# A change to a kernel

A Trainium2 kernel in Tile. Each change is traced through the code before it is run; then its result is given, and at the end why.

## The inputs

From the reference program:

~~~python
D_MODEL = 2048
BATCH = 1
SEQ = 256
DEPTH = 2
N_MIXERS = 4
HEAD_DIM = 128
N_SB_HEADS = D_MODEL // HEAD_DIM
N_FOX_HEADS = D_MODEL // HEAD_DIM
SWA_HEAD_DIM = 64
N_SWA_HEADS = D_MODEL // SWA_HEAD_DIM
N_SWA_KV_HEADS = N_SWA_HEADS // 8
WINDOW = 128
MLA_HEADS = D_MODEL // 128
Q_LORA = D_MODEL // 4
KV_LORA = D_MODEL // 8
QK_NOPE = 128
QK_ROPE = 64
V_HEAD = 128
ROPE_THETA = 10000.0
MEM_LEN = 256
MEM_HEADS = 4
MEM_HEAD_DIM = 128
D_FF = ((8 * D_MODEL // 3 + 255) // 256) * 256
CONV_WIDTH = 3
NUM_BUCKETS = 32
MAX_DISTANCE = 128
Q_BLOCK = 128
EPS = 1e-6
SB_W = N_SB_HEADS * HEAD_DIM
FOX_W = N_FOX_HEADS * HEAD_DIM
SWA_W = N_SWA_HEADS * SWA_HEAD_DIM
SWA_KV_W = N_SWA_KV_HEADS * SWA_HEAD_DIM
MLA_W = MLA_HEADS * V_HEAD
MEM_W = MEM_HEADS * MEM_HEAD_DIM
kernel_name = 'hybrid_interleaved_sb_fox_swa_mla'
~~~

The reference program's inputs, by name, type and shape:

~~~text
x: float32 [1, 256, 2048]
mem: float32 [1, 256, 2048]
positions: int32 [1, 256]
rel_bias: float32 [32, 32]
attn_norm: float32 [2, 2048]
mem_norm: float32 [2, 2048]
w_mem_kv: float32 [2, 2048, 1024]
ffn_norm: float32 [2, 2048]
ffn_w_up: float32 [2, 2048, 11264]
ffn_conv_w: float32 [2, 3, 11264]
ffn_conv_b: float32 [2, 11264]
ffn_w_down: float32 [2, 5632, 2048]
final_norm: float32 [2048]
sb_w_in: float32 [1, 2048, 6656]
sb_w_out: float32 [1, 2560, 2048]
fox_w_in: float32 [1, 2048, 6672]
fox_b_f: float32 [1, 16]
fox_w_out: float32 [1, 2560, 2048]
swa_w_in: float32 [0, 2048, 3072]
swa_sinks: float32 [0, 32]
swa_w_out: float32 [0, 2560, 2048]
mla_w_in: float32 [0, 2048, 1344]
mla_q_norm: float32 [0, 512]
mla_w_uq: float32 [0, 512, 3072]
mla_kv_norm: float32 [0, 256]
mla_w_ukv: float32 [0, 256, 4096]
mla_w_out: float32 [0, 2560, 2048]
~~~

## The kernel

This version passes the check below. Parts that the changes do not touch are left out, as marked.

~~~python
from contextlib import ExitStack
import concourse.bass as bass
import concourse.tile as tile
from concourse import mybir
from concourse._compat import with_exitstack
F32 = mybir.dt.float32
F32R = mybir.dt.float32r
BF16 = mybir.dt.bfloat16
AF = mybir.ActivationFunctionType
ALU = mybir.AluOpType
AX = mybir.AxisListType
P = 128
T = 256
HD = 128
MH = 4
EPS = 1e-6
SCALE = HD ** -0.5
NEG = -1e30
CW = 1024
SPARE = 7
AHEAD = 2
SHIFT = 16
RAW = 7
def thirds(nf):
    a = (nf + 2) // 3
    b = (nf - a + 1) // 2
    return [a, b, nf - a - b]
class Nothing:
    def __getattr__(self, name):
        return self
    def __call__(self, *args, **kwargs):
        return self
    def __getitem__(self, key):
        return self
class Ordered:
    def __init__(self, tc, engine):
        self.tc, self.engine, self.last = tc, engine, None
    def __getattr__(self, name):
        op = getattr(self.engine, name)
        def issue(*args, **kwargs):
            r = op(*args, **kwargs)
            if self.last is not None:
                self.tc.add_manual_dep(r.ins, self.last,
                                       mybir.DependencyInfo(mybir.DependencyClass.NoSync,
                                                            mybir.DependencyReason.DATA), reason="order")
            self.last = r.ins.name
            return r
        return issue
class Late:
    def __init__(self, trunk, items, lo, hi):
        self.trunk, self.items, self.lo, self.hi = trunk, items, lo, hi
    def __len__(self):
        return self.hi - self.lo
    def __iter__(self):
        for i in range(self.lo, self.hi):
            self.trunk.need(self.items, i + 1)
            yield self.items[i]
class Trunk:
    def __init__(self, ctx, tc, a, out, chunks):
        self.a, self.out = a, out
        self.KT = a["xT"].shape[1]
        self.NH = a["wq0"].shape[0]
        self.NF = a["wg0"].shape[0]
        self.chunks, self.moving, self.dry = (*chunks, False) if chunks is not None else ([], set(), True)
        if self.dry:
            no = Nothing()
            self.sp = self.act = self.dve = self.pool = self.pe = no
            self.cp = self.rawp = self.wp = self.padp = self.bigp = self.slots = no
            self.pairp = self.vp = self.sm = self.rp = self.acc = self.zp = self.misc = no
        else:
            nc = tc.nc
            self.sp, self.act, self.dve, self.pool, self.pe = (
                Ordered(tc, e) for e in (nc.sync, nc.scalar, nc.vector, nc.gpsimd, nc.tensor))
            pool = lambda n, b, **k: ctx.enter_context(tc.tile_pool(name=n, bufs=b, **k))
            psum = dict(space=bass.MemoryType.PSUM)
            self.padp = pool("pad", 1)
            self.bigp = pool("big", 1)
            self.wp = pool("w", 1)
            self.slots = pool("slots", MH + max(self.NH, self.KT) + SPARE)
            self.vp = pool("v", 1)
            self.pairp = pool("pair", 3)
            self.rawp = pool("raw", RAW)
            self.cp = pool("const", 1)
            self.sm = pool("small", 2)
            self.rp = pool("rp", 2)
            self.acc = pool("acc", 4, **psum)
# ... lines 87 to 90 left out
        self.chunk = self.loaded = self.copied = 0
        self.raws, self.ws, self.subs = {}, {}, []
    def nm(self, s):
        self.n += 1
        return f"{s}_{self.n}"
    def slot(self, dt=F32R, n=2 * T):
        return self.slots.tile([P, 2 * T], dt, tag="slot", name=self.nm("s"))[:, :n]
    def pair(self, dt=F32):
        return self.pairp.tile([P, 2, 384], dt, tag="pair", name=self.nm("p"))
    def small(self, tag, shape):
        return self.sm.tile(shape, F32, tag=tag, name=self.nm(tag))
    def acc_bank(self):
        return self.acc.tile([P, 2 * T], F32, tag="acc", name=self.nm("acc"))
    def misc_bank(self):
        return self.misc.tile([P, 2 * T], F32, tag="misc", name=self.nm("misc"))
    def pair_bank(self):
        return self.zp.tile([P, 2, 2 * T], F32, tag="zp", name=self.nm("zp"))
    def load(self, name, shape):
        t = self.cp.tile(shape, F32, tag=name, name=name)
        self.act.dma_start(t, self.a[name])
        return t
    def filled(self, name, value, n=P):
        t = self.cp.tile([P, n], F32, tag=name, name=name)
        self.pool.memset(t, value)
        return t
    def triangle(self, name, dt, op, inside, outside, cm, step, blocks=(0,)):
        n = (blocks[-1] + 1) * P
        t = self.slot(F32, n)
        self.pool.memset(t, inside)
        for b in blocks:
            d = t[:, b * P:(b + 1) * P]
            self.pool.affine_select(out=d, in_=d, compare_op=op, fill=outside, base=0, pattern=[[step, P]],
                                    channel_multiplier=cm)
        r = self.cp.tile([P, n], dt, tag=name, name=name)
        self.dve.tensor_copy(r, t)
        return r
    def consts(self):
        self.gains = self.load("gains", [P, 7, self.KT])
        self.mhalf = self.filled("mhalf", -0.5, 2)
        warm = self.small("ms", [P, 2])
        self.act.copy(warm, self.mhalf)
        self.ones = self.filled("ones", 1.0)
        self.ident = self.filled("ident", 0.0)
        self.pool.affine_select(out=self.ident, in_=self.ident, compare_op=ALU.not_equal, fill=1.0, base=0,
                                pattern=[[-1, P]], channel_multiplier=1)
    def late_consts(self):
        cp = self.cp
        self.cw = self.load("convw", [P, 2, 3, 2 * self.NF])
        self.cb = self.load("convb", [P, 2, 2 * self.NF])
        self.bf = self.load("bf", [P, P])
        self.identb = cp.tile([P, P], BF16, tag="identb", name="identb")
        self.dve.tensor_copy(self.identb, self.ident)
        self.negones = cp.tile([P, P], F32R, tag="negones", name="negones")
        self.dve.tensor_scalar(out=self.negones, in0=self.ones, scalar1=-1.0, scalar2=None, op0=ALU.mult)
        yield
        self.negL = self.triangle("negL", F32R, ALU.is_ge, -1.0, 0.0, 1, -1)
        yield
        self.mcausal = self.triangle("mcausal", BF16, ALU.is_ge, 0.0, NEG, 1, -1, (0, 1))
        yield
        self.U = self.triangle("U", F32, ALU.is_ge, 1.0, 0.0, -1, 1)
        self.fsum = cp.tile([P, P], F32, tag="fsum", name="fsum")
        self.pool.memset(self.fsum, 0.0)
        for r in range(0, 6 * self.NH, self.NH):
            for i in range(2):
                d = self.fsum[:, r:r + self.NH]
                self.pool.affine_select(out=d, in_=d, compare_op=ALU.not_equal, fill=1.0, base=-i * self.NH,
                                        pattern=[[-1, self.NH]], channel_multiplier=1)
        yield 3
        heads, self.gate_rows = [], []
        for i, name in enumerate(("queries", "keys")):
            t = cp.tile([P, self.NH], F32, tag=name, name=name)
            self.pool.memset(t, 0.0)
            for b in (0, 32, 64):
                self.pool.affine_select(out=t, in_=t, compare_op=ALU.not_equal, fill=1.0, base=-b - i * self.NH,
                                        pattern=[[-1, self.NH]], channel_multiplier=1)
            heads.append(t)
        yield 2
        for t, name in zip(heads, ("in_queries", "in_keys")):
            r = cp.tile([P, 1], F32, tag=name, name=name)
            self.dve.tensor_reduce(out=r, in_=t, axis=AX.X, op=ALU.add)
            self.gate_rows.append(r)
        self.head_rows = cp.tile([P, self.NH], F32, tag="head_rows", name="head_rows")
        self.dve.tensor_tensor(out=self.head_rows, in0=heads[0], in1=heads[1], op=ALU.add)
    def spawn(self, gen, delay=-1):
        self.bg.append([0, gen])
        if delay < 0:
            self.step(self.bg[-1])
        else:
            self.bg[-1][0] = delay
    def step(self, job):
        try:
            job[0] += next(job[1]) or 0
        except StopIteration:
            self.bg.remove(job)
    def tick(self):
        for job in list(self.bg):
            if job[0] > 0:
                job[0] -= 1
            else:
                self.step(job)
        for sub in self.subs:
            sub()
        self.subs = []
    def need(self, res, n):
        while len(res) < n:
            self.tick()
    def drain(self):
        while self.bg:
            self.tick()
    def load_chunk(self, i, pieces=1):
        src = self.chunks[i]
        n = src.shape[-1]
        raw = self.rawp.tile([P, CW], F32, tag="raw", name=self.nm("raw"))[:, :n]
        for j in range(pieces):
            s = slice(j * n // pieces, (j + 1) * n // pieces)
            self.sp.dma_start(raw[:, s], src[:, s])
        self.raws[i] = raw
    def weight(self, name, i):
        return self.wp.tile([P, CW + (SHIFT if name == "wl" else 0)], F32R, tag=f"{name}{i % (AHEAD + 1)}",
                            name=self.nm(name))
    def shift(self, i):
        return 0 if i in self.moving else SHIFT
    def split_pieces(self, i, pieces):
        raw = self.raws.pop(i)
        n = raw.shape[-1]
        wh, wl = self.weight("wh", i)[:, :n], self.weight("wl", i)[:, self.shift(i):self.shift(i) + n]
        self.ws[i] = (wh, wl)
        for j in range(pieces):
            s = slice(j * n // pieces, (j + 1) * n // pieces)
            self.act.copy(wh[:, s], raw[:, s])
            yield lambda s=s: self.dve.tensor_tensor(out=wl[:, s], in0=raw[:, s], in1=wh[:, s].bitcast(F32),
                                                     op=ALU.subtract)
    def split_chunk(self, i):
        self.subs.extend(self.split_pieces(i, 1))
    def stream(self, src, moving=False):
        if self.dry:
            if moving:
                self.moving.add(len(self.chunks))
            self.chunks.append(src)
            return Nothing(), Nothing()
        i = self.chunk
        self.chunk += 1
        last = len(self.chunks)
        last_load = min(i + AHEAD + RAW, self.loaded + 2, last)
        while self.loaded < last_load:
            self.load_chunk(self.loaded)
            self.loaded += 1
        while self.copied < min(i + AHEAD + 1, last):
            self.split_chunk(self.copied)
            self.copied += 1
        return self.ws.pop(i)
    def mm(self, out, l, r, start=False, stop=False):
        self.pe.matmul(out, l, r, start=start, stop=stop, skip_group_check=True)
    def mm3(self, out, lh, ll, rh, rl, start, stop):
        self.mm(out, lh, rh, start, False)
        self.mm(out, lh, rl, False, False)
        self.mm(out, ll, rh, False, stop)
    def colmm(self, ps, w, c0, acts, start, stop):
        wh, wl = w
        for i, x in enumerate(acts):
            s = slice((c0 + i) * P, (c0 + i + 1) * P)
            last = stop and i == len(acts) - 1
            self.mm(ps, wh[:, s], x, start and i == 0, last)
            self.mm(ps[:, :T], wl[:, s], x[:, :T], False, last)
            if i % 4 == 3 or i == len(acts) - 1:
                self.tick()
    def col_job(self, src, acts):
        per = CW // P
        for c in range(0, len(acts), per):
            part = acts[c:c + per]
            w = self.stream(src[:, c * P:(c + len(part)) * P])
            if c == 0:
                ps = self.acc_bank()
            self.colmm(ps, w, 0, part, c == 0, c + per >= len(acts))
        return ps
    def row_job(self, src, acts, before=None):
        nch = src.shape[0]
        for c in range(nch):
            wh, wl = self.stream(src[c], True)
            if before:
                before(c + 2)
            if c == 0:
                pss = [self.acc_bank() for _ in range(2)]
            for i in range(2):
                x = acts[2 * c + i]
                s = slice(i * 512, (i + 1) * 512)
                first, last = c == i == 0, c == nch - 1 and i == 1
                if before:
                    for j, (at, w) in enumerate(((0, wh), (T, wh), (0, wl))):
                        for b in range(2):
                            self.mm(pss[b], x[:, at + b * P:at + (b + 1) * P], w[:, s], first and j == 0,
                                    last and j == 2)
                else:
                    for b in range(2):
                        self.mm3(pss[b], x[:, b * P:(b + 1) * P], x[:, T + b * P:T + (b + 1) * P],
                                 wh[:, s], wl[:, s], first, last)
                self.tick()
        return pss
    def high(self, dst, src):
        self.act.copy(dst, src)
    def low(self, dst, src, high):
        self.dve.tensor_tensor(out=dst, in0=src, in1=high.bitcast(F32), op=ALU.subtract)
    def gain_high(self, dst, x, g):
        self.act.activation(dst[:, :T], x, AF.Copy, scale=g)
    def gain_low(self, dst, x, g):
        self.dve.scalar_tensor_tensor(out=dst[:, T:], in0=x, scalar=g, in1=dst[:, :T].bitcast(F32),
                                      op0=ALU.mult, op1=ALU.subtract)
    def new_ssq(self):
        return [self.rp.tile([P, T], F32, tag="ssq", name=self.nm("ssq"), bufs=1)]
    def square(self, ssq, x, k):
        sq = ssq[0] if k == 0 else self.slot(F32, T)
        self.act.activation(sq, x, AF.Square)
        return sq
    def add_square(self, ssq, sq, k):
        if k > 0:
            self.pool.tensor_tensor(out=ssq[0], in0=ssq[0], in1=sq, op=ALU.add)
        if k == self.KT - 1:
            ssq.append(None)
    def row_squares(self, name, ssq, lead):
        n = self.KT * P // 512
        part = self.small("part", [P, 2, n])
        pieces = [(b, q) for b in range(2) for q in range(n)]
        raws = []
        for j in range(len(pieces) + lead):
            if j < len(pieces):
                b, q = pieces[j]
                raws.append(self.slot(F32))
                self.sp.dma_start(raws[-1], self.a[name][b][:, q * 512:(q + 1) * 512])
            if j >= lead:
                b, q = pieces[j - lead]
                raw = raws[j - lead]
                self.act.activation(raw, raw, AF.Square, accum_out=part[:, b, q:q + 1])
            if j < len(pieces) + lead - 1:
                yield
        total = self.small("total", [P, 2])
        self.dve.tensor_reduce(out=total, in_=part, axis=AX.X, op=ALU.add)
        ssq.append(total)
    def rnorm(self, ssq, res, scaled=False, rows=False):
        while len(ssq) < (1 if rows else 2):
            yield
        if rows:
            sums = ssq[0]
        else:
            if ssq[1] is None:
                yield 1
            ps = self.misc_bank()
            parts = [sq for sq in ssq if sq is not None]
            for i, sq in enumerate(parts):
                for b in range(2):
                    self.mm(ps[:, b:b + 1], sq[:, b * P:(b + 1) * P], self.ones[:, 0:1], i == b == 0,
                            i == len(parts) - 1)
            yield
            sums = ps[:, 0:2]
        ms = self.small("ms", [P, 2])
        self.dve.tensor_scalar(out=ms, in0=sums, scalar1=1.0 / (self.KT * P), scalar2=EPS,
                               op0=ALU.mult, op1=ALU.add)
        rcol = self.small("rcol", [P, 2])
        self.pool.tensor_tensor(out=rcol, in0=ms, in1=self.mhalf, op=ALU.pow)
        yield
        if res is not None:
            res.append(rcol)
            yield
        self.rB_ps = ps = self.misc_bank()
        for b in range(2):
            self.mm(ps[:, b * P:(b + 1) * P], rcol[:, b:b + 1].to_broadcast([P, P]), self.ident, b == 0, True)
        yield
        rB = self.rp.tile([P, T], F32, tag="rB", name=self.nm("rB"))
        self.act.copy(rB, ps[:, :T])
        got = [rB]
        if scaled:
            rBs = self.rp.tile([P, T], F32, tag="rBs", name=self.nm("rBs"), bufs=1)
            self.dve.tensor_scalar(out=rBs, in0=rB, scalar1=SCALE, scalar2=None, op0=ALU.mult)
            got.append(rBs)
        res.extend(got)
    def halves(self, ps, rB):
        t = self.slot(F32, T)
        self.act.copy(t, ps[:, T:])
        self.dve.tensor_tensor(out=t, in0=ps[:, :T], in1=t, op=ALU.add)
        self.dve.tensor_tensor(out=t, in0=t, in1=rB, op=ALU.mult)
        return t
    def scaled_split(self, dst, ps, res, i):
        while len(res) <= i:
            yield
        t = self.halves(ps, res[i])
        yield
        self.high(dst[:, :T], t)
        yield
        self.low(dst[:, T:], t, dst[:, :T])
    def row_split(self, dst, pss, res):
        while not res:
            yield
        rcol = res[0]
        for b in range(2):
            s = rcol[:, b:b + 1]
            self.act.activation(dst[:, b, 0], pss[b], AF.Copy, scale=s)
            yield
            self.dve.scalar_tensor_tensor(out=dst[:, b, 1], in0=pss[b], scalar=s, in1=dst[:, b, 0].bitcast(F32),
                                          op0=ALU.mult, op1=ALU.subtract)
    def tri_values(self, v, hs, a_h, a_l, os_):
        ps = self.misc_bank()
        for i in range(2):
            q = ps[:, i * T:(i + 1) * T]
            h, l = a_h[:, i], a_l[:, i]
            self.mm3(q, v[:, 0, 0, hs[i]], v[:, 0, 1, hs[i]], h[:, :T], l[:, :T], i == 0, True)
            self.mm3(q[:, P:], v[:, 1, 0, hs[i]], v[:, 1, 1, hs[i]], h[:, T:], l[:, T:], False, True)
        yield from self.outputs(ps, os_)
    def outputs(self, ps, os_):
        yield
        for i, o in enumerate(os_):
            self.high(o[:, :T], ps[:, i * T:(i + 1) * T])
        yield
        for i, o in enumerate(os_):
            self.low(o[:, T:], ps[:, i * T:(i + 1) * T], o[:, :T])
    def strict(self, t):
        for b in (0, 2):
            d = t[:, :, b * P:(b + 1) * P]
            self.pool.affine_select(out=d, in_=d, compare_op=ALU.is_gt, fill=0.0, base=0,
                                    pattern=[[0, 2], [1, P]], channel_multiplier=-1)
    def sb_pair(self, qs, ks, v, hs, os_):
        z = self.pair_bank()
        for i in range(2):
            q, k = qs[i], ks[i]
            self.mm3(z[:, i, :T], k[:, :P], k[:, T:T + P], q[:, :T], q[:, T:], True, True)
            self.mm3(z[:, i, T:384], k[:, P:T], k[:, T + P:], q[:, P:T], q[:, T + P:], False, True)
        zz = z[:, :, :384]
        yield
        sp = self.pair()
        self.act.activation(sp, zz, AF.Abs)
        yield
        self.act.activation(sp, sp, AF.Exp, scale=-1.0)
        yield
        self.act.activation(sp, sp, AF.Ln, bias=1.0)
        yield
        self.dve.scalar_tensor_tensor(out=sp, in0=zz, scalar=0.0, in1=sp, op0=ALU.max, op1=ALU.add)
        yield
        self.strict(sp)
        yield
        sh, sl = self.pair(F32R), self.pair(F32R)
        self.high(sh, sp)
        yield
        self.low(sl, sp, sh)
        yield 1
        for i in range(2):
            for s in (sh[:, i], sl[:, i]):
                self.mm(z[:, i, :384], self.negL, s, stop=True)
                self.mm(z[:, i, P:T], self.negones, s[:, T:], stop=True)
        yield
        w = self.pair()
        self.act.activation(w, zz, AF.Exp)
        yield
        self.strict(w)
# ... lines 442 to 446 left out
        yield
        yield from self.tri_values(v, hs, ah, al, os_)
    def softmax(self, s, w, parts):
        n = len(parts)
        nmx, den, rec = (self.small(t, [P, 4]) for t in ("nmx", "den", "rec"))
        for i, (h, c) in enumerate(parts):
            self.dve.tensor_reduce(out=nmx[:, i:i + 1], in_=s[:, h, c], axis=AX.X, op=ALU.max, negate=True)
        yield
        for i, (h, c) in enumerate(parts):
            self.act.activation(w[h][:, c], s[:, h, c], AF.Exp, bias=nmx[:, i:i + 1], accum_out=den[:, i:i + 1])
        yield
        self.dve.reciprocal(rec[:, :n], den[:, :n])
        for i, (h, c) in enumerate(parts):
            self.dve.tensor_scalar(out=w[h][:, c], in0=w[h][:, c], scalar1=rec[:, i:i + 1], scalar2=None,
                                   op0=ALU.mult)
        yield 1
    def fox_gates(self, xg, res):
        KT, NH = self.KT, self.NH
        n = KT * NH
        raw = self.slot(F32, n).rearrange("p (k h) -> p k h", h=NH)
        self.sp.dma_start(raw, self.a["wf"])
        while len(res) < 3:
            yield
        rcol = res[0]
        W = 2 * NH
        wfs = []
        for k in range(0, KT, 4):
            wf = self.slot()
            parts = wf.rearrange("p (k r a h) -> p k r a h", k=4, a=2, h=NH)
            src = raw[:, k:k + 4].unsqueeze(2).to_broadcast([P, 4, P // W, NH])
# ... lines 477 to 481 left out
        ps = self.misc_bank()
# ... lines 483 to 489 left out
        ps = self.misc_bank()
# ... lines 491 to 508 left out
        ps = self.misc_bank()
# ... lines 510 to 513 left out
        c, rest = self.slot(F32, T), self.slot(F32, T)
        self.act.copy(c, ps[:, :T])
        yield
        hi, mid = self.slot(BF16, T), self.slot(BF16, T)
        c3 = self.slot(BF16, T)
        self.dve.tensor_copy(hi, c)
        self.dve.tensor_tensor(out=rest, in0=c, in1=hi, op=ALU.subtract)
# ... lines 521 to 526 left out
        queries, keys = self.gate_rows
        neg = self.small("neg", [P, 1])
        self.dve.tensor_scalar(out=neg, in0=queries, scalar1=-1.0, scalar2=None, op0=ALU.mult)
        ck, cq = (self.cp.tile([P, T], BF16, tag=n, name=n) for n in ("ck", "cq"))
        self.dve.tensor_scalar(out=ck, in0=c3, scalar1=keys[:, 0:1], scalar2=queries[:, 0:1],
                               op0=ALU.mult, op1=ALU.add)
        self.dve.tensor_scalar(out=cq, in0=c3, scalar1=neg[:, 0:1], scalar2=keys[:, 0:1],
                               op0=ALU.mult, op1=ALU.add)
        self.gates = [ck, cq]
    def fox_pair(self, qs, ks, v, hs, os_, h0):
        while not self.gates:
            yield
        ck, cq = self.gates
        ch = self.slot(BF16).rearrange("p (i q) -> p i q", i=2)
        for i in range(2):
            self.dve.tensor_scalar(out=ch[:, i], in0=cq, scalar1=self.head_rows[:, h0 + i:h0 + i + 1], scalar2=None,
                                   op0=ALU.mult)
        yield
        s = self.pair_bank()
        q0, q1, d = slice(0, P), slice(P, T), slice(T, 384)
        for i in range(2):
            q, k, z = qs[i], ks[i], s[:, i]
            self.mm3(z[:, :T], q[:, q1], q[:, T + P:], k[:, :T], k[:, T:], True, True)
            self.mm3(z[:, d], q[:, q0], q[:, T:T + P], k[:, q0], k[:, T:T + P], False, True)
            self.mm(z[:, :T], ch[:, i, q1], ck, stop=True)
            self.mm(z[:, d], ch[:, i, q0], ck[:, q0], stop=True)
            self.mm(z[:, P:384], self.identb, self.mcausal, stop=True)
        yield
        w = self.pair()
        yield from self.softmax(s, [w[:, i] for i in range(2)],
                                [(i, c) for i in range(2) for c in (slice(0, T), d)])
        pt = self.pair_bank()
# ... lines 559 to 566 left out
        yield
        yield from self.tri_values(v, hs, ph, pl, os_)
    def mem_pair(self, qs, h0, os_):
        s = self.pair_bank()
        for i in range(2):
            q, k = qs[i], self.memk[h0 + i]
            for b in range(2):
                self.mm3(s[:, i, b * T:(b + 1) * T], q[:, b * P:(b + 1) * P], q[:, T + b * P:T + (b + 1) * P],
                         k[:, :T], k[:, T:], b == 0, True)
        yield
        w = [self.slot(F32) for _ in range(2)]
        yield from self.softmax(s, w, [(i, slice(b * T, (b + 1) * T)) for i in range(2) for b in range(2)])
        pt = self.pair_bank()
        for i in range(2):
# ... lines 581 to 584 left out
        yield
        ph, pl = [self.slot() for _ in range(2)], [self.slot() for _ in range(2)]
        for i in range(2):
            self.high(ph[i], pt[:, i])
# ... lines 589 to 591 left out
        yield
        ps = self.misc_bank()
        for i in range(2):
            hs = slice((h0 + i) * HD, (h0 + i + 1) * HD)
            for m in range(2):
                mt = slice(m * T, (m + 1) * T)
                self.mm3(ps[:, i * T:(i + 1) * T], self.memv[:, m, 0, hs], self.memv[:, m, 1, hs],
                         ph[i][:, mt], pl[i][:, mt], i == m == 0, m == 1)
        yield from self.outputs(ps, os_)
    def then(self, gen, done, items):
        yield from gen
        done.extend(items)
    def mem_load(self, l, xm):
        KT = self.KT
        raws = {}
        for k in range(0, KT + 4, 2):
            if k < KT:
                raws[k] = self.slot(F32)
                self.sp.dma_start(raws[k], self.a["memT"][:, k:k + 2, :].rearrange("p a t -> p (a t)"))
            if k < 4:
                yield 3
                continue
            for j in range(2):
                m = k - 4 + j
                src = raws[k - 4][:, j * T:(j + 1) * T]
                g = self.gains[:, 2 + l, m:m + 1]
                t = self.slot()
                self.gain_high(t, src, g)
                yield
                self.gain_low(t, src, g)
                xm.append(t)
            if l == 0:
                yield
    def mem_norm(self, ssq):
        res = []
        yield from self.rnorm(ssq, res, rows=True)
        self.mrcol = self.cp.tile([P, 2], F32, tag="mrcol", name="mrcol")
        self.mrB = self.cp.tile([P, T], F32, tag="mrB", name="mrB")
        yield
        self.dve.tensor_copy(self.mrcol, res[0])
        self.dve.tensor_copy(self.mrB, res[1])
        self.mres.extend([self.mrcol, self.mrB])
    def mem_kv(self, l, xm):
        a = self.a
        self.need(xm, self.KT)
        self.memk = []
        for h in range(MH):
            ps = self.col_job(a[f"wmk{l}"][h], xm)
            t = self.bigp.tile([P, 2 * T], F32R, tag=f"memk{h}", name=self.nm("memk"))
            self.spawn(self.scaled_split(t, ps, self.mres, 1))
            self.memk.append(t)
        pss = self.row_job(a[f"wmv{l}"], xm)
        self.memv = self.bigp.tile([P, 2, 2, 512], F32R, tag="memv", name=self.nm("memv"))
        self.spawn(self.row_split(self.memv, pss, self.mres))
    def mixer(self, l, ssq, before=None):
        a, xg = self.a, self.xg
        os_, om, xm, res = [], [], [], []
        self.spawn(self.rnorm(ssq, res, True, rows=bool(before)), 15 if before else 2)
        if before:
            self.spawn(self.row_squares("xR", ssq, 6), 1)
            mssq = []
            self.spawn(self.row_squares("memR", mssq, 6), 10)
            self.spawn(self.mem_norm(mssq), 26)
        self.spawn(self.mem_load(l, xm), 12 if before else 3)
        if l == 1:
            self.spawn(self.fox_gates(xg, res), 0)
        for g in range(self.NH // 4):
            pss = self.row_job(a[f"wv{l}"][g], xg, before if g == 0 else None)
            if before and g == 0:
                self.spawn(self.late_consts())
            v = self.vp.tile([P, 2, 2, 512], F32R, tag="v", name=self.nm("v"))
            self.spawn(self.row_split(v, pss, res))
            for p in range(2):
                qs, ks, hs, oo = [], [], [], []
                for i in range(2):
                    h = 4 * g + 2 * p + i
                    for name, dst, r in (("wq", qs, 2), ("wk", ks, 1)):
                        ps = self.col_job(a[f"{name}{l}"][h], xg)
                        dst.append(self.slot())
                        self.spawn(self.scaled_split(dst[-1], ps, res, r))
                    hs.append(slice((2 * p + i) * HD, (2 * p + i + 1) * HD))
                    oo.append(self.slot())
                os_.extend(oo)
                if l == 0:
                    self.spawn(self.sb_pair(qs, ks, v, hs, oo), 2)
                else:
                    self.spawn(self.fox_pair(qs, ks, v, hs, oo, 4 * g + 2 * p), 1)
            if g == 0:
                self.mem_kv(l, xm)
        for p in range(MH // 2):
            qs, oo = [], []
            for i in range(2):
                ps = self.col_job(a[f"wqm{l}"][2 * p + i], xg)
                qs.append(self.slot())
                self.spawn(self.scaled_split(qs[-1], ps, res, 2))
                oo.append(self.slot())
            self.spawn(self.then(self.mem_pair(qs, 2 * p, oo), om, oo), 4 if p else 5)
        return os_, om
    def project(self, parts, done):
        for n0 in range(0, self.KT, 4):
            pss = []
            for i, (src, per, acts) in enumerate(parts):
                last = i == len(parts) - 1
                for j in range(0, 4, per):
                    w = self.stream(src(n0 + j))
                    for m in range(per):
                        if i == 0:
                            pss.append(self.acc_bank())
                        self.colmm(pss[j + m], w, m * len(acts), acts, i == 0, last)
                        if last:
                            self.spawn(self.add_to_x(n0 + j + m, pss[j + m], done))
    def add_to_x(self, n, ps, done):
        x = self.x[:, n]
        for half in (ps[:, T:], ps[:, :T]):
            self.dve.tensor_tensor(out=x, in0=half, in1=x, op=ALU.add)
        if done:
            yield
            yield from done(n)
    def next_norm(self, g):
        ssq = self.new_ssq()
        def done(n):
            x, gain = self.x[:, n], self.gains[:, g, n:n + 1]
            self.gain_high(self.xg[n], x, gain)
            sq = self.square(ssq, x, n)
            yield
            self.gain_low(self.xg[n], x, gain)
            self.add_square(ssq, sq, n)
        return ssq, done
    def to_rows(self):
        n = self.KT * P // 512
        self.xr = [pool.tile([P, n, 512], F32, tag=tag, name=f"xr{tag}")
                   for pool, tag in ((self.bigp, "memv"), (self.vp, "v"))]
        self.gain_rows = []
        for g in range(n):
            t = self.bigp.tile([P, 512], F32, tag=f"memk{g}", name=f"gr{g}")
            self.sp.dma_start(t, self.a["gainR"][:, g * 512:(g + 1) * 512])
            self.gain_rows.append(t)
        for k in range(0, self.KT, 2):
            ps = self.misc_bank()
            for b in range(2):
                for j in range(2):
# ... lines 733 to 735 left out
            for b in range(2):
                self.act.copy(self.xr[b][:, k // 4, k % 4 * P:(k % 4 + 2) * P], ps[:, b * T:(b + 1) * T])
            yield 1
    def project_rows(self, src, n, hid, lo, last):
# ... lines 740 to 742 left out
        for g in range(ng):
            pss = None
            held = AHEAD + 1 if last and g == ng - 1 else 1
            for c0 in [*range(nch - held), nch - held]:
                ws = []
                for c in range(c0, nch if c0 == nch - held else c0 + 1):
                    w = self.stream(src[g][:, c * CW:min((c + 1) * CW, n * 512)], True)
                    ws.extend((w, c, i) for i in range(min(2, n - 2 * c)))
                if pss is None:
                    pss = [self.acc_bank() for _ in range(2)]
                steps = [((b,), t) for b in range(2) for t in ws] if len(ws) > 2 else [((0, 1), t) for t in ws]
                for bs, ((wh, wl), c, i) in steps:
                    self.need(hid, lo + 2 * c + i + 1)
                    x, s = hid[lo + 2 * c + i], slice(i * 512, (i + 1) * 512)
                    end = 2 * c + i == n - 1
                    for b in bs:
                        self.mm3(pss[b], x[:, b * P:(b + 1) * P], x[:, T + b * P:T + (b + 1) * P],
                                 wh[:, s], wl[:, s], c == i == 0, end)
                    if len(bs) > 1 or i:
                        self.tick()
                    if end:
                        for b in bs:
                            self.spawn(self.add_to_rows(b, g, pss[b], last))
    def add_to_rows(self, b, g, ps, last):
        x = self.xr[b][:, g]
        self.dve.tensor_tensor(out=x, in0=ps, in1=x, op=ALU.add)
        if not last:
            return
        if g < 3:
            yield
        self.act.activation(self.slot(F32), x, AF.Square, accum_out=self.parts[b][:, g:g + 1])
# ... lines 774 to 779 left out
    def final_start(self):
        n = self.KT * P // 512
        self.y = self.x.rearrange("p (b k) t -> p b (k t)", b=2)
        self.parts = [self.small(f"part{b}", [P, n]) for b in range(2)]
    def finish(self, b):
        total, ms, r = (self.small(f"{t}{b}", [P, 1]) for t in ("total", "ms", "r"))
        self.dve.tensor_reduce(out=total, in_=self.parts[b], axis=AX.X, op=ALU.add)
        self.dve.tensor_scalar(out=ms, in0=total, scalar1=1.0 / (self.KT * P), scalar2=EPS, op0=ALU.mult, op1=ALU.add)
        self.pool.tensor_tensor(out=r, in0=ms, in1=self.mhalf[:, 0:1], op=ALU.pow)
        for g, dma in ((2, self.act), (0, self.sp), (1, self.act), (3, self.sp)):
            y = self.y[:, b, g * 512:(g + 1) * 512]
            if g == 2:
                self.act.activation(y, y, AF.Copy, scale=r)
            else:
                self.dve.tensor_scalar(out=y, in0=y, scalar1=r, scalar2=None, op0=ALU.mult)
            dma.dma_start(self.out[b][:, g * 512:(g + 1) * 512], y)
# ... lines 796 to 809 left out
    def gate(self, ps, rn, l, j, out):
        s = yield from self.conv(ps, rn, l, j)
        self.act.activation(s, s, AF.Silu)
        out.append(s)
    def value(self, ps, rn, l, j, gate, hid):
        c = yield from self.conv(ps, rn, l, self.NF + j)
        while not gate:
            yield
        self.dve.tensor_tensor(out=c, in0=c, in1=gate[0], op=ALU.mult)
        yield
        h = self.slot()
        self.high(h[:, :T], c)
        yield
        self.low(h[:, T:], c, h[:, :T])
        hid.append(h)
    def ffn(self, l, ssq):
        a = self.a
        rn, hid = [], []
# ... lines 828 to 850 left out
    def start(self):
        KT = self.KT
        def fetch(p):
            if 2 * p < KT:
                self.sp.dma_start(self.x[:, 2 * p:2 * p + 2], self.a["xT"][:, 2 * p:2 * p + 2])
        def prepare(p, piece=None):
            for k in (2 * p, 2 * p + 1) if 2 * p < KT else ():
                x, g = self.x[:, k], self.gains[:, 0, k:k + 1]
                self.gain_high(self.xg[k], x, g)
                low = next(piece) if piece else None
                self.gain_low(self.xg[k], x, g)
                if piece:
                    low()
# ... lines 864 to 873 left out
    def place(self):
        self.blank(self.padp, "pad", 1920)
        for i in range(AHEAD + 1):
            for name in ("wh", "wl"):
                t = self.weight(name, i)
                if not self.dry:
                    self.pool.memset(t[:, :1].bitcast(F32), 0.0)
            self.blank(self.wp, f"gap{i}", 512 - 4 * SHIFT)
    def blank(self, pool, tag, size):
        if not self.dry:
            t = pool.tile([P, size // 4], F32, tag=tag, name=tag)
            self.pool.memset(t[:, :1], 0.0)
    def run(self):
        KT = self.KT
        self.place()
        xg = self.bigp.tile([P, KT, 2 * T], F32R, tag="xg", name="xg")
        self.x = self.bigp.tile([P, KT, T], F32, tag="x", name="x")
# ... lines 891 to 893 left out
        ssq, before = self.start()
# ... lines 895 to 907 left out
def trunk_kernel(ctx, tc, arrays, out):
    order = Trunk(ctx, tc, arrays, out, None)
    order.run()
    Trunk(ctx, tc, arrays, out, (order.chunks, order.moving)).run()
def pack(i):
    import numpy as np
    f = {k: np.asarray(v) for k, v in i.items()}
    D = f["x"].shape[-1]
    KT = D // P
    NH = D // HD
    FF = f["ffn_w_down"].shape[1]
    NF = FF // P
    MW = MH * HD
    def cols(w):
        K, N = w.shape
        return np.ascontiguousarray(w.reshape(K // P, P, N // P, P).transpose(2, 1, 0, 3)).reshape(N // P, P, K)
    def rows(w):
        K, N = w.shape
        t = w.reshape(K // (2 * P), 2, P, N // 512, 512).transpose(3, 0, 2, 1, 4)
        return np.ascontiguousarray(t).reshape(N // 512, K // (2 * P), P, 1024)
    def act(x):
        return np.ascontiguousarray(x[0].T.reshape(KT, P, T).transpose(1, 0, 2))
    def vec(g):
        return g.reshape(g.shape[:-1] + (-1, P))
# ... lines 932 to 939 left out
    bf = np.zeros((P, P), np.float32)
# ... lines 941 to 967 left out
def kernel(**inputs):
# ... lines 969 to 973 left out
    aps = {k: nc.dram_tensor(f"in_{k}", v.shape, mybir.dt.from_np(v.dtype), kind="ExternalInput").ap()
           for k, v in arrays.items()}
    shape = (2, P, arrays["gainR"].shape[1])
    out = nc.dram_tensor("out_y", shape, F32, kind="ExternalOutput").ap()
# ... lines 978 to 983 left out
~~~

## The check

Each version is built for the chip and then run in the instruction-level simulator with its race detector on. The run must end, and the outputs must be finite and agree with the reference within bounds. A version can fail by a data race, a semaphore race, a deadlock, NaN or inf, wrong values, a read of memory that it has not written, or a refusal by the build. The simulator fills memory that was never written with NaN and refuses most reads of bytes that still belong to an earlier tile. Tile gives a tile its slot at its first write; tiles of one tag take their slots in the order in which the code first writes them, while other ready work may be reordered; a deadlock over slots is found when the kernel is built.

## Change 1, to the kernel above

~~~diff
--- before.py
+++ after.py
@@ -121,9 +121,10 @@
             d = t[:, b * P:(b + 1) * P]
             self.pool.affine_select(out=d, in_=d, compare_op=op, fill=outside, base=0, pattern=[[step, P]],
                                     channel_multiplier=cm)
+        yield 1
         r = self.cp.tile([P, n], dt, tag=name, name=name)
         self.dve.tensor_copy(r, t)
-        return r
+        setattr(self, name, r)
     def consts(self):
         self.gains = self.load("gains", [P, 7, self.KT])
         self.mhalf = self.filled("mhalf", -0.5, 2)
@@ -135,19 +136,17 @@
                                 pattern=[[-1, P]], channel_multiplier=1)
     def late_consts(self):
         cp = self.cp
-        self.cw = self.load("convw", [P, 2, 3, 2 * self.NF])
-        self.cb = self.load("convb", [P, 2, 2 * self.NF])
-        self.bf = self.load("bf", [P, P])
         self.identb = cp.tile([P, P], BF16, tag="identb", name="identb")
         self.dve.tensor_copy(self.identb, self.ident)
         self.negones = cp.tile([P, P], F32R, tag="negones", name="negones")
         self.dve.tensor_scalar(out=self.negones, in0=self.ones, scalar1=-1.0, scalar2=None, op0=ALU.mult)
         yield
-        self.negL = self.triangle("negL", F32R, ALU.is_ge, -1.0, 0.0, 1, -1)
-        yield
-        self.mcausal = self.triangle("mcausal", BF16, ALU.is_ge, 0.0, NEG, 1, -1, (0, 1))
-        yield
-        self.U = self.triangle("U", F32, ALU.is_ge, 1.0, 0.0, -1, 1)
+        yield from self.triangle("negL", F32R, ALU.is_ge, -1.0, 0.0, 1, -1)
+        yield
+        yield from self.triangle("mcausal", BF16, ALU.is_ge, 0.0, NEG, 1, -1, (0, 1))
+        yield
+        yield from self.triangle("U", F32, ALU.is_ge, 1.0, 0.0, -1, 1)
+        yield
         self.fsum = cp.tile([P, P], F32, tag="fsum", name="fsum")
         self.pool.memset(self.fsum, 0.0)
         for r in range(0, 6 * self.NH, self.NH):
@@ -171,6 +170,10 @@
             self.gate_rows.append(r)
         self.head_rows = cp.tile([P, self.NH], F32, tag="head_rows", name="head_rows")
         self.dve.tensor_tensor(out=self.head_rows, in0=heads[0], in1=heads[1], op=ALU.add)
+        yield 20
+        self.bf = self.load("bf", [P, P])
+        self.cw = self.load("convw", [P, 2, 3, 2 * self.NF])
+        self.cb = self.load("convb", [P, 2, 2 * self.NF])
     def spawn(self, gen, delay=-1):
         self.bg.append([0, gen])
         if delay < 0:
@@ -306,62 +309,55 @@
             self.pool.tensor_tensor(out=ssq[0], in0=ssq[0], in1=sq, op=ALU.add)
         if k == self.KT - 1:
             ssq.append(None)
-    def row_squares(self, name, ssq, lead):
+    def row_norm(self, name, out, lead):
         n = self.KT * P // 512
         part = self.small("part", [P, 2, n])
-        pieces = [(b, q) for b in range(2) for q in range(n)]
-        raws = []
-        for j in range(len(pieces) + lead):
-            if j < len(pieces):
-                b, q = pieces[j]
-                raws.append(self.slot(F32))
-                self.sp.dma_start(raws[-1], self.a[name][b][:, q * 512:(q + 1) * 512])
+        raws = [self.bigp.tile([P, n, 512], F32, tag="memv", name=self.nm("row"))[:, q] for q in range(n)]
+        raws += [self.bigp.tile([P, 512], F32, tag=f"memk{q}", name=self.nm("row")) for q in range(n)]
+        for j in range(2 * n + lead):
+            if j < 2 * n:
+                self.sp.dma_start(raws[j], self.a[name][j // n][:, j % n * 512:(j % n + 1) * 512])
             if j >= lead:
-                b, q = pieces[j - lead]
-                raw = raws[j - lead]
-                self.act.activation(raw, raw, AF.Square, accum_out=part[:, b, q:q + 1])
-            if j < len(pieces) + lead - 1:
+                i = j - lead
+                self.act.activation(raws[i], raws[i], AF.Square, accum_out=part[:, i // n, i % n:i % n + 1])
+            yield
+        total, ms, rcol = (self.small(t, [P, 2]) for t in ("total", "ms", "rcol"))
+        self.dve.tensor_reduce(out=total, in_=part, axis=AX.X, op=ALU.add)
+        self.dve.tensor_scalar(out=ms, in0=total, scalar1=1.0 / (self.KT * P), scalar2=EPS, op0=ALU.mult, op1=ALU.add)
+        self.pool.tensor_tensor(out=rcol, in0=ms, in1=self.mhalf, op=ALU.pow)
+        yield 1
+        out.append(rcol)
+    def rnorm(self, ssq, res, scaled=False, rcol=None):
+        if rcol is None:
+            while len(ssq) < 2:
                 yield
-        total = self.small("total", [P, 2])
-        self.dve.tensor_reduce(out=total, in_=part, axis=AX.X, op=ALU.add)
-        ssq.append(total)
-    def rnorm(self, ssq, res, scaled=False, rows=False):
-        while len(ssq) < (1 if rows else 2):
-            yield
-        if rows:
-            sums = ssq[0]
-        else:
-            if ssq[1] is None:
-                yield 1
+            yield 1
             ps = self.misc_bank()
-            parts = [sq for sq in ssq if sq is not None]
-            for i, sq in enumerate(parts):
-                for b in range(2):
-                    self.mm(ps[:, b:b + 1], sq[:, b * P:(b + 1) * P], self.ones[:, 0:1], i == b == 0,
-                            i == len(parts) - 1)
-            yield
-            sums = ps[:, 0:2]
-        ms = self.small("ms", [P, 2])
-        self.dve.tensor_scalar(out=ms, in0=sums, scalar1=1.0 / (self.KT * P), scalar2=EPS,
-                               op0=ALU.mult, op1=ALU.add)
-        rcol = self.small("rcol", [P, 2])
-        self.pool.tensor_tensor(out=rcol, in0=ms, in1=self.mhalf, op=ALU.pow)
-        yield
-        if res is not None:
-            res.append(rcol)
-            yield
-        self.rB_ps = ps = self.misc_bank()
+            for b in range(2):
+                self.mm(ps[:, b:b + 1], ssq[0][:, b * P:(b + 1) * P], self.ones[:, 0:1], b == 0, True)
+            yield
+            ms = self.small("ms", [P, 2])
+            self.dve.tensor_scalar(out=ms, in0=ps[:, 0:2], scalar1=1.0 / (self.KT * P), scalar2=EPS,
+                                   op0=ALU.mult, op1=ALU.add)
+            rcol = [self.small("rcol", [P, 2])]
+            self.pool.tensor_tensor(out=rcol[0], in0=ms, in1=self.mhalf, op=ALU.pow)
+            yield
+        while not rcol:
+            yield
+        rcol = rcol[0]
+        res.append(rcol)
+        yield
+        ps = self.misc_bank()
         for b in range(2):
             self.mm(ps[:, b * P:(b + 1) * P], rcol[:, b:b + 1].to_broadcast([P, P]), self.ident, b == 0, True)
         yield
         rB = self.rp.tile([P, T], F32, tag="rB", name=self.nm("rB"))
         self.act.copy(rB, ps[:, :T])
-        got = [rB]
+        res.append(rB)
         if scaled:
             rBs = self.rp.tile([P, T], F32, tag="rBs", name=self.nm("rBs"), bufs=1)
             self.dve.tensor_scalar(out=rBs, in0=rB, scalar1=SCALE, scalar2=None, op0=ALU.mult)
-            got.append(rBs)
-        res.extend(got)
+            res.append(rBs)
     def halves(self, ps, rB):
         t = self.slot(F32, T)
         self.act.copy(t, ps[:, T:])
@@ -622,9 +618,9 @@
                 xm.append(t)
             if l == 0:
                 yield
-    def mem_norm(self, ssq):
+    def mem_norm(self, rcol):
         res = []
-        yield from self.rnorm(ssq, res, rows=True)
+        yield from self.rnorm(None, res, False, rcol)
         self.mrcol = self.cp.tile([P, 2], F32, tag="mrcol", name="mrcol")
         self.mrB = self.cp.tile([P, T], F32, tag="mrB", name="mrB")
         yield
@@ -646,19 +642,20 @@
     def mixer(self, l, ssq, before=None):
         a, xg = self.a, self.xg
         os_, om, xm, res = [], [], [], []
-        self.spawn(self.rnorm(ssq, res, True, rows=bool(before)), 15 if before else 2)
         if before:
-            self.spawn(self.row_squares("xR", ssq, 6), 1)
-            mssq = []
-            self.spawn(self.row_squares("memR", mssq, 6), 10)
-            self.spawn(self.mem_norm(mssq), 26)
+            xcol, mcol = [], []
+            self.spawn(self.rnorm(None, res, True, xcol), 15)
+            self.spawn(self.row_norm("xR", xcol, 8), 0)
+            self.spawn(self.row_norm("memR", mcol, 13), 18)
+            self.spawn(self.mem_norm(mcol), 30)
+            self.spawn(self.late_consts(), 17)
+        else:
+            self.spawn(self.rnorm(ssq, res, True), 2)
         self.spawn(self.mem_load(l, xm), 12 if before else 3)
         if l == 1:
             self.spawn(self.fox_gates(xg, res), 0)
         for g in range(self.NH // 4):
             pss = self.row_job(a[f"wv{l}"][g], xg, before if g == 0 else None)
-            if before and g == 0:
-                self.spawn(self.late_consts())
             v = self.vp.tile([P, 2, 2, 512], F32R, tag="v", name=self.nm("v"))
             self.spawn(self.row_split(v, pss, res))
             for p in range(2):
~~~

### Trace

1. The diff, hunk by hunk.
- `triangle` becomes a generator: slot fill, `yield 1`, then the `cp` tile, `setattr`.
- `late_consts` uses `yield from`; `bf`, `convw`, `convb` load at its end after `yield 20`.
- `row_squares` becomes `row_norm`: raws move from `slots` to `bigp` tags `memv` and `memk0..3` (one buffer each), DMAs on SP, Squares on ACT; `ms` and `rcol` move in.
- `rnorm` takes a list `rcol`, drops `rB_ps`, and appends its results one at a time.
- `mem_norm` takes the list.
- `mixer` sets new spawn delays: xR 0 (lead 8), memR 18 (lead 13), mem_norm 30, late_consts 17; rnorm keeps 15.

2. `triangle`. `negL`, `mcausal` and `U` now appear as attributes under the `name` passed, which equals the old attribute names. The bodies are real generators, driven by `yield from`. The slot `t` is memset in full over `n` columns before `affine_select`. The copy follows in code, and Tile orders it after the Pool writes.

3. `late_consts` timing. It is spawned with delay 17, so its first step is at tick 18, about 16 ticks of the first `row_job` plus two. The first reader of `negL` is `sb_pair`, spawned after four `col_job`s of two streams and four ticks each; it also passes `strict` and several yields first. `negL` is ready a few ticks after 18. `cw` and `cb` are read in `conv`, whose lines are left out, far later in the FFN. `bf` belongs to the layer-1 gates. These names are written in time as far as the print shows.

4. `rnorm`. With `rcol=None` it waits for `len(ssq) < 2` to end and sums `ssq[0]`, which `add_square` finishes before appending `None`. With a list it waits until `row_norm` appends. `res[0]`, `res[1]`, `res[2]` are polled by `len(res)`, so separate appends suit `row_split`, `scaled_split` and `fox_gates`. The matmul operands are SBUF, and the output is a misc bank. The removed `rB_ps` may have a reader in left-out lines; that is not guessed at.

5. `row_norm` tiles. The size is n = 16·128/512 = 4. The line is `raws = [self.bigp.tile([P, n, 512], F32, tag="memv", ...)[:, q] for q in range(n)]`. Is that one 8 KiB tile cut in four? The `tile(...)` call stands inside the comprehension, so it runs for every q: four different tiles of tag `memv`, each sliced at its own q. `bigp` is `pool("big", 1)`, so the tag has one slot. The four `memk{q}` tiles have different tags and do not share among themselves.

6. Consequence for slots. A tile takes its slot at its first write, here `self.sp.dma_start(raws[j], ...)`. The DMA into raws[1] can therefore go only after raws[0] is released, and the release depends on all its accessors: the DMA at j = 0 and the Square at j = lead. Likewise DMA 2 waits for Square 1, and DMA 3 for Square 2. Code order puts DMA 1 at j = 1 but Square 0 at j = 8 (xR) or j = 13 (memR). SP and ACT are both wrapped in `Ordered`, which adds a dependency from each instruction to the one before it on that engine, so neither stream can be reordered around the waiting instruction.

7. Does that only slow things, or close a cycle? A cycle needs an ACT instruction before Square 0 that waits on an SP DMA issued after DMA 1. First xR: DMA 1 is at tick 2, in stream 0; Square 0 is at tick 9, in stream 4. By stream 4 the ACT copies reach chunk 6 (`i + AHEAD + 1` = 7 chunks). Loads after stream 0 have grown by at most two over what `start` had loaded. If `start` left 4 or fewer loaded, chunk 6 is loaded after DMA 1 and the cycle closes. Part of `start` is left out, so this instance is likely but not settled.

8. memR, from printed lines alone. `row_norm("memR", mcol, 13)` has delay 18: `tick` counts the delay down, so j = 0 is at tick 19, DMA 1 at tick 20, Square 0 (j = 13) at tick 32.
`mem_load` has delay 12: k = 0 at tick 13 and `yield 3`; k = 2 at tick 17 and `yield 3`; k = 4 at tick 21. At tick 21 it issues `self.sp.dma_start(raws[4], ...)`, behind DMA 1 in SP's order. Its `gain_high` for raws[0] is at tick 21, with one more yield per j and one for `l == 0`, so k = 6 falls at tick 24 and k = 8 at tick 27. At k = 8, `gain_high(t, src, g)` on ACT reads `raws[4]`, five ticks before Square 0.

9. Closing the loop: memR DMA 1 waits for the `memv` slot, that is for memR Square 0. Square 0 stands on ACT behind `gain_high` of memT raws[4]. That `gain_high` waits for the memT k = 4 DMA. That DMA stands on SP behind DMA 1. No member can go first. Could weight-chunk lookahead break it? No: the memT DMA is not a chunk load, and the order is fixed by `Ordered`. Could the tick counts be off by one? The margins are 20 < 21 and 27 < 32; spawn order inside a tick shifts nothing that large.

10. Remaining places. Handing `memv` and `memk` on to `mem_kv` uses equal sizes (8 KiB and 2 KiB). The pow on Pool, Square in place and `accum_out` are the same operand kinds as before. `total`, `ms`, `rcol` are written before being read.

11. Weighing. The finding is a cyclic wait over the single `memv` slot between ordered SP and ACT streams; the xR instance may close earlier still, and the memR one is fixed by the printed lines. It is met at scheduling, before any value is computed. The forecast is a deadlock found at the build.

Verdict before the run: it deadlocks (chance of passing: 4 in 100).

### Result

The version deadlocked.

~~~text
DeadlockException: Deadlock detected!
Tile row_70_422 (needed by I-442, InstDMACopy from kernel.py::41) is waiting for a slot of tag 'memv' of pool 'big' (bufs=1); all of that tag's slots are held by row_69_421.
If the tiles on a line above must be live at the same time, raise bufs= for their tag or give some of them another tag.
  line 975, in kernel: with tile.TileContext(nc) as tc:
~~~

## Trying a fix

Steps 5 and 6 found this: row_70 and row_69 are consecutive comprehension tiles of tag 'memv' in pool 'big', whose bufs=1 leaves the DMA of row_70 without a slot. The repair tried here is to call tile once and slice that tile; extra buffers would cost space. Both callers share the line.

~~~diff
--- before.py
+++ after.py
@@ -313,5 +313,6 @@
         n = self.KT * P // 512
         part = self.small("part", [P, 2, n])
-        raws = [self.bigp.tile([P, n, 512], F32, tag="memv", name=self.nm("row"))[:, q] for q in range(n)]
+        row = self.bigp.tile([P, n, 512], F32, tag="memv", name=self.nm("row"))
+        raws = [row[:, q] for q in range(n)]
         raws += [self.bigp.tile([P, 512], F32, tag=f"memk{q}", name=self.nm("row")) for q in range(n)]
         for j in range(2 * n + lead):
~~~

One memv tile and four memk tiles now hold all eight pieces, in the same total space. The Squares of xR end at tick 16, before the first DMA of memR at tick 19, and those of memR end at tick 39, before mem_kv starts near tick 48, so no slot is wanted too early. The remaining risk is a reader of rB_ps in left-out lines, or a slot shortage from the new delays; both look small. Chance of passing: 88 in 100.

The patched version passed the check.

The passing run confirms that one `tile` call, sliced four times, removes the wait of one piece for the `memv` slot of another in the same `row_norm` call; the patched version was not run on a chip. The patch cures the fault and keeps the rest of the change. It gives up nothing within one `row_norm` call: the pieces lie apart in one tile, so each DMA can go before the first Square. The printed lines show no other place to mend.

## Why change 1 failed

The code and the message give the rule: a tag with one buffer cannot hold a second tile whose first write, on in-order queues, must precede the last reader of the first. A `tile` call inside a comprehension makes such tiles, one for each q. Before the change these lines took every piece from `self.slot(F32)`, whose pool has `MH + max(self.NH, self.KT) + SPARE` = 4 + 16 + 7 = 27 buffers.

On a chip. The build stops while the instructions are being ordered, so no program exists and nothing reaches a chip.

The trace in hindsight. The forecast was right. Step 5 decided it by seeing that the `tile` call runs for every q, and step 6 added the release rule and the `Ordered` chains. The failing run confirms the `memv` deadlock. Names 69 and 70 point to memR, though this rests in part on how many names the left-out lines draw. On that reading the xR cycle that step 7 called likely, resting on the left-out part of `start`, did not close. Recounted, the memR ticks of steps 8 and 9 hold. The doubt in step 4 about a reader of `rB_ps` is answered by the passing run of the patched version, which still sets no such attribute.

To carry over. When staging tiles move to a tag with one buffer, check whether `tile()` stands inside the loop or comprehension. If a second tile's first write is issued before the first tile's last reader on in-order queues, look for a wait that closes the cycle: the last reader, or an instruction ahead of it on its queue, that needs work queued behind that write.
